# A change to a kernel

A Trainium2 kernel in raw Bass. Each change is traced through the code before it is run; then its result is given, and at the end why.

## The inputs

From the reference program:

~~~python
D_MODEL = 1024
BATCH = 1
SEQ = 1024
DEPTH = 1
DEC_BATCH = 8
DEC_SEQ = 4
PAST_LEN = 2048
PAGE_SIZE = 128
EXPAND = 2
D_MIX = EXPAND * D_MODEL
D_ATTN = D_MIX // 2
D_CONV = D_MIX - D_ATTN
HEAD_DIM = 64
N_HEADS = D_ATTN // HEAD_DIM
N_KV = 2
HPG = N_HEADS // N_KV
D_KV = N_KV * HEAD_DIM
BLK = 64
N_SEL = 16
WINDOW = 512
CMP_HID = 2 * HEAD_DIM
CONV_W = 3
N_BUCKETS = 32
MAX_DIST = 128
Q_BLOCK = 128
EPS = 1e-6
NEG = -1e30
PROJ_SIZES = (D_ATTN, D_KV, D_KV, D_KV, D_KV, D_KV, D_KV, 3 * N_HEADS, D_CONV, D_CONV, D_CONV, D_MIX)
D_IN = sum(PROJ_SIZES)
kernel_name = "hymba_nsa_shortconv_adaln_step"
_drawn_inputs = setup_inputs
def setup_inputs(seed: int = 0) -> dict:
    key = jax.random.key(seed)
    ks = jax.random.split(key, 32)
    n_pages = PAST_LEN // PAGE_SIZE
    n_used = DEC_BATCH * n_pages
    n_pool = n_used + n_used // 4
    win_buf = min(WINDOW, PAST_LEN)
    def nrm(k, shape, s=1.0):
        return s * jax.random.normal(k, shape, jnp.float32)
    page_table = jax.random.permutation(ks[0], n_pool)[:n_used].reshape(DEC_BATCH, n_pages).astype(jnp.int32)
    kv_page = (DEPTH, n_pool, PAGE_SIZE, N_KV, HEAD_DIM)
    kv_win = (DEPTH, DEC_BATCH, win_buf, N_KV, HEAD_DIM)
    return {
        "x_prompt": nrm(ks[1], (BATCH, SEQ, D_MODEL)),
        "x_sample": nrm(ks[2], (DEC_BATCH, DEC_SEQ, D_MODEL)),
        "cache_k_cmp": nrm(ks[3], kv_page),
        "cache_v_cmp": nrm(ks[4], kv_page),
        "cache_k_slc": nrm(ks[5], kv_page),
        "cache_v_slc": nrm(ks[6], kv_page),
        "cache_k_win": nrm(ks[7], kv_win),
        "cache_v_win": nrm(ks[8], kv_win),
        "state_conv": nrm(ks[9], (DEPTH, DEC_BATCH, CONV_W - 1, D_CONV)),
        "page_table": page_table,
        "c_prompt": nrm(ks[10], (BATCH, D_MODEL)),
        "c_sample": nrm(ks[11], (DEC_BATCH, D_MODEL)),
        "ada_w": nrm(ks[12], (DEPTH, D_MODEL, 3 * D_MODEL), 0.5 * D_MODEL ** -0.5),
        "ada_b": nrm(ks[13], (DEPTH, 3 * D_MODEL), 0.02),
        "norm_g": 1.0 + nrm(ks[14], (DEPTH, D_MODEL), 0.02),
        "w_in": nrm(ks[15], (DEPTH, D_MODEL, D_IN), D_MODEL ** -0.5),
        "cmp_pe_k": nrm(ks[16], (DEPTH, BLK, HEAD_DIM), 0.1),
        "cmp_w1_k": nrm(ks[17], (DEPTH, BLK * HEAD_DIM, CMP_HID), (BLK * HEAD_DIM) ** -0.5),
        "cmp_w2_k": nrm(ks[18], (DEPTH, CMP_HID, HEAD_DIM), CMP_HID ** -0.5),
        "cmp_pe_v": nrm(ks[19], (DEPTH, BLK, HEAD_DIM), 0.1),
        "cmp_w1_v": nrm(ks[20], (DEPTH, BLK * HEAD_DIM, CMP_HID), (BLK * HEAD_DIM) ** -0.5),
        "cmp_w2_v": nrm(ks[21], (DEPTH, CMP_HID, HEAD_DIM), CMP_HID ** -0.5),
        "conv_w": nrm(ks[22], (DEPTH, CONV_W, D_CONV), 0.5),
        "w_out": nrm(ks[23], (DEPTH, D_MIX, D_MODEL), D_MIX ** -0.5),
        "rel_bias": nrm(ks[24], (N_BUCKETS, N_HEADS), 0.5),
        "final_g": 1.0 + nrm(ks[25], (D_MODEL,), 0.02),
    }
def setup_inputs(seed=0):
    import zlib
    import numpy as np
    out = dict(_drawn_inputs(seed))
    spreads = {}
    factors = {'cache_k_cmp': 4.714,
     'cache_v_cmp': 3.38,
     'cache_k_slc': 7.066,
     'cache_v_slc': 6.008,
     'cmp_pe_k': 8.0,
     'cmp_pe_v': 8.0,
     'rel_bias': 3.376,
     'final_g': 2.803}
    for name, (base, spread) in spreads.items():
        noise = np.random.default_rng([zlib.crc32(name.encode()), seed]).standard_normal(out[name].shape)
        drawn = base * np.exp(spread * noise) if base else spread * noise
        out[name] = __import__('jax').numpy.asarray(drawn.astype(out[name].dtype))
    for name, factor in factors.items():
        out[name] = (out[name] * factor).astype(out[name].dtype)
    return out
~~~

## The kernel

This version passes the check below. Parts that the changes do not touch are left out, as marked.

~~~python
from contextlib import ExitStack
import concourse.bass as bass
from concourse import mybir
ALU = mybir.AluOpType
ACT = mybir.ActivationFunctionType
AX = mybir.AxisListType
F32 = mybir.dt.float32
F32R = mybir.dt.float32r
I32 = mybir.dt.int32
P = 128
D = 1024
S = 1024
# ... lines 13 to 16 left out
NTT = S // P + 1
CH = TOK // 3
PAST, PAGE, WIN, BLK = 2048, 128, 512, 64
NH, NG, HD = 16, 2, 64
# ... lines 21 to 23 left out
NPB = S // BLK
# ... lines 25 to 37 left out
NPT5 = 8
TILE_ORDER = (0, 2, 4, 6, 7, 5, 3, 1)
NWE = 7
def build(nc: "bass.Bass", x_prompt, x_sample, cache_k_cmp, cache_v_cmp, cache_k_slc, cache_v_slc, cache_k_win,
# ... lines 42 to 49 left out
    def sb(name, shape, dt=F32, cx=None):
        return (cx or ctx).enter_context(nc.sbuf_tensor(name, shape, dt))
    def sem(name):
        return ctx.enter_context(nc.semaphore(name))
    def ext(ap, *dims):
        return bass.AP(ap.tensor, ap.offset, [*[list(x) for x in ap.ap], *[list(x) for x in dims]])
    def flat(ap, off, dims):
        return bass.AP(ap.tensor, off, [list(x) for x in dims])
    def f32(ap):
        return ap.bitcast(F32)
    with ctx:
        PS = ctx.enter_context(nc.psum_tensor("PS", [P, 8, 512], F32))
# ... lines 62 to 67 left out
        ident = sb("ident", [P, P])
# ... lines 69 to 77 left out
        sg = sb("sg", [P, NTT, 3 * NH])
# ... lines 79 to 146 left out
        c4 = ExitStack()
        ksh, ksl, kwh, kwl = (sb(n, [P, NG, S], F32R, c4) for n in ("ksh", "ksl", "kwh", "kwl"))
        pr2 = sb("pr2", [P, 4, S], cx=c4)
        NSEL, NWIN = PAST // P, WIN // P
        kb1 = sb("kb1", [P, NSEL, DKV], cx=c4)
        kwb = [sb(f"kwb{i}", [P, NWIN, DKV], cx=c4) for i in range(2)]
        edge = sb("edge", [P, P], cx=c4)
        edger = sb("edger", [P, P], F32R, c4)
        identr = sb("identr", [P, P], F32R, c4)
        anyc = sb("anyc", [P, 1], cx=c4)
        pr = [sb(f"pr{i}", [P, 4, S], cx=c4) for i in range(2)]
        prc = [sb(f"prc{i}", [P, 4, P], cx=c4) for i in range(3)]
        cs = sb("cs", [P, 4, NPB], cx=c4)
        nm = sb("nm", [P, 3, 8], cx=c4)
        rsum = sb("rsum", [P, 3, 8], cx=c4)
        rrec = sb("rrec", [P, 3, 8], cx=c4)
        rg = sb("rg", [P, 3, 8], cx=c4)
        qb = [sb(f"qb{i}", [P, 4, P], F32R, c4) for i in range(4)]
        pt = [sb(f"ptt{i}", [P, 4, P], cx=c4) for i in range(NPT5)]
        zau = [sb(f"zau{i}", [P, 2, P], cx=c4) for i in range(2)]
        mixs = [sb(f"mixs{i}", [P, 2, P], cx=c4) for i in range(2)]
# ... lines 168 to 174 stand in the diff
        wedge = sb("wedge", [P, TS], cx=c4)
        nb = sb("nb", [P, P], cx=c4)
        nbnew = sb("nbnew", [P, 4, SAMP], cx=c4)
        nbc = sb("nbc", [P, 2], cx=c4)
        gr = sb("gr", [P, 4, 3], cx=c4)
# ... lines 180 to 185 stand in the diff
        woh, wor, wol = {}, {}, {}
        def weights(j, cx=None):
            woh[j] = sb(f"woh{j}", [P, D], F32R, cx)
# ... lines 189 to 197 left out
        kwb.append(sb("kwb2", [P, NWIN, DKV], cx=c5))
# ... lines 199 to 241 left out
        const_ld, c_ld, row_st, rel_ld = sem("const_ld"), sem("c_ld"), sem("row_st"), sem("rel_ld")
        adaw_ld = [sem(f"adaw_ld{i}") for i in range(4)]
        ct_pe, ct_dve, ada_mm, ada_ev, ada_t, ada_col = (sem(n) for n in
            ("ct_pe", "ct_dve", "ada_mm", "ada_ev", "ada_t", "ada_col"))
        x_ld = [sem(f"x_ld{i}") for i in range(2)]
        x_ms, x_act, x_n, x_t, h_ev, h_hi, h_lo = (sem(n) for n in ("x_ms", "x_act", "x_n", "x_t", "h_ev", "h_hi", "h_lo"))
        wk_ld, wk_hi, wk_lo, kv_mm, kv_ev = (sem(n) for n in ("wk_ld", "wk_hi", "wk_lo", "kv_mm", "kv_ev"))
        dch, pch = sem("dch"), sem("pch")
        wr_ld = [sem(f"wr_ld{i}") for i in range(2)]
        w_hi, w_lo, p2_mm = sem("w_hi"), sem("w_lo"), sem("p2_mm")
        p2_ev = [sem(f"p2_ev{i}") for i in range(2)]
        q_hi, y_rdy, tail_rdy, tail_t, tail_ev = (sem(n) for n in
            ("q_hi", "y_rdy", "tail_rdy", "tail_t", "tail_ev"))
        ych_st, zab_st, q_st = sem("ych_st"), sem("zab_st"), sem("q_st")
        tb_mm, tb_ev, tb_rel = sem("tb_mm"), sem("tb_ev"), sem("tb_rel")
        out_st, xz = sem("out_st"), sem("xz")
        nout = [0]
        idx_ld, idx_a, idx_b, kc_st = sem("idx_ld"), sem("idx_a"), sem("idx_b"), sem("kc_st")
        xq_ld = [sem(f"xq_ld{i}") for i in range(4)]
        xp_ld = [sem(f"xp_ld{i}") for i in range(4)]
        w2_ld, x3_t, x3_mm, pe_rdy, hs_rdy, c3_mm, c3_hi, c3_ev = (sem(n) for n in
            ("w2_ld", "x3_t", "x3_mm", "pe_rdy", "hs_rdy", "c3_mm", "c3_hi", "c3_ev"))
# ... lines 264 to 271 stand in the diff
        c5_ld, g_st, gr_ld = sem("c5_ld"), sem("g_st"), sem("gr_ld")
        kg_ld = [sem(f"kg_ld{i}") for i in range(3)]
        vg_ld = [sem(f"vg_ld{i}") for i in range(4)]
        kw_ld = [sem(f"kw_ld{i}") for i in range(3)]
        vw_ld = [sem(f"vw_ld{i}") for i in range(4)]
        q5_rdy, nbn_rdy, t5, ev5, ev5d, pick_mm, pick_rdy, e5c, s5_mm, s5_ev, m5, e5, b5_rd, o5_mm, o5_cp, ot_t, mix5_rdy, mix5_st, kn_t, kn_ev = (
            sem(n) for n in ("q5_rdy nbn_rdy t5 ev5 ev5d pick_mm pick_rdy e5c s5_mm s5_ev m5 e5 b5_rd o5_mm o5_cp ot_t mix5_rdy mix5_st kn_t kn_ev".split()))
        wo_ld = [(x, 128) for x in xp_ld + q_ld]
        mr_ld = [sem(f"mr_ld{i}") for i in range(2)]
        xf_ld = [sem(f"xf_ld{i}") for i in range(2)]
        c6_ld, wo_hi, wo_lo, m_hi, m_lo, y_mm, y_ev, y_sum, y_act, y_ms, y_out, y_st = (
            sem(n) for n in "c6_ld wo_hi wo_lo m_hi m_lo y_mm y_ev y_sum y_act y_ms y_out y_st".split())
# ... lines 284 to 288 left out
        NU = 32
        NI = 2 * NU
        def unit(u):
            return u // 8, TILE_ORDER[u % 8]
        def head_of(u, h):
            return 8 * (h // 2) + 2 * (u // 8) + h % 2
        def pairs(t):
            return t.rearrange("p (g j) -> p g j", g=NG)
        def tiles_of(w):
            i = unit(w // 2)[1]
            return i + 1 if w % 2 == 0 else min(i + 1, 5) + 1
        def keys_of(w):
            k = (tiles_of(w) - w % 2) * P
            return k, {5: [384, 256], 6: [512, 256], 7: [384, 512], 8: [512, 512]}.get(k // P, [k])
        score_bank, score_prior, at, held_by = [], [], 0, {}
        for n in range(4 * NI):
# ... lines 305 to 308 left out
            score_prior.append(max(held_by.get(b, -1) for b in banks))
            held_by.update((b, n) for b in banks)
            at = (at + len(banks)) % 4
        def score_cols(b0, w):
            k, parts = keys_of(w)
# ... lines 314 to 317 left out
        tile0 = [0]
        for w in range(NI):
            tile0.append(tile0[-1] + tiles_of(w))
        def slots(w):
            n = tiles_of(w)
            cuts = [(n * q + 2) // 4 for q in range(5)]
# ... lines 324 to 333 stand in the diff
            return 10 * (b // 2) + 6 * max(0, b // 2 - 1) + 5 * (b % 2) + (5 if win else 4)
        def copied(n):
            return (ev5d if by_dve[n] else ev5), sum(x == by_dve[n] for x in by_dve[:n + 1])
# ... lines 337 to 339 left out
            def link(self, ins):
                self.n += 1
                ins.then_inc(self.s, 1)
                self.eng.wait_ge(self.s, self.n)
# ... lines 344 to 362 left out
        def _(sp):
            sp.dma_start(vrow[0:1, :], c_prompt).then_inc(c_ld, 16)
            sp.dma_start(vrow[1:9, :], c_sample).then_inc(c_ld, 16)
            sp.dma_start(ident[:, :], k_ident).then_inc(const_ld, 16)
# ... lines 367 to 379 left out
            sp.dma_start(rowd, bass.AP(rv.tensor, rv.offset, [list(rv.ap[0]), [0, P], [1, XW]])).then_inc(row_st, 16)
# ... lines 381 to 384 left out
            def load_w(j, kind, first):
# ... lines 386 to 388 left out
                for at, (c0_, w) in zip((0, 64), wcol(j, kind)):
                    sp.dma_start(wr[kind % 2][:, :, at:at + w], w3[:, :, c0_:c0_ + w]).then_inc(wr_ld[kind % 2], 16 if kind in (QQ, ZA) else 16)
# ... lines 391 to 405 left out
            for c, (pe_, w1_, rows_) in enumerate(((cmp_pe_k, cmp_w1_k, p_kc), (cmp_pe_v, cmp_w1_v, p_vc))):
# ... lines 407 to 416 left out
                if c == 0:
                    for a in range(2):
                        for t, src in zip(w2, (cmp_w2_k, cmp_w2_v)):
                            sp.dma_start(t[:, 64 * a:64 * a + 64], src.rearrange("l p c -> (l p) c")).then_inc(w2_ld, 16)
            sp.wait_ge(x3_t, 80)
            sp.dma_start(near[:, :, :], flat(rowd, P - 1, [(XW - 1, P), (P * XW, NH), (1, 2 * P)])).then_inc(c4_ld, 16)
# ... lines 423 to 425 left out
            def load_q(u):
                jp, i = unit(u)
                if u >= 4:
                    sp.wait_ge(s_mm, 8 * (u - 3))
                sp.dma_start(f32(qb[u % 4][:, :, :]), flat(f32(qst), 4 * jp * P * S + i * P, [(S, P), (P * S, 4), (1, P)])).then_inc(q_ld[u % 4], 16)
# ... lines 431 to 437 stand in the diff
                    sp.wait_ge(t5, keys_turned(b - 3, True))
                sp.dma_start(kwb[b % 3][:, :, :], cache_k_win[0, b].rearrange("(p i) g d -> p (i g d)", i=NWIN)).then_inc(kw_ld[b % 3], 16)
            def load_vw(b):
# ... lines 441 to 443 left out
            def load_tables():
# ... lines 445 to 448 left out
                for b2 in range(2):
                    half = slice(64 * b2, 64 * b2 + 64)
                    sp.dma_start(nb[half, :], flat(rowd, P - 1, [(P * XW, NH), (XW - 1, TS), (1, P)])).then_inc(c5_ld, 16)
                    for a in range(2):
                        sp.dma_start(nbc[half, a:a + 1], flat(rowd, XR - 65 + 64 * a, [(P * XW, NH), (XW - 1, TS), (1, 1)]), allow_slow_non_contiguous=True).then_inc(c5_ld, 16)
                for b in range(NB):
                    half = slice(64 * (b % 2), 64 * (b % 2) + 64)
                    for a in range(3):
                        sp.dma_start(gr[half, b // 2, a:a + 1], flat(gated, TS * b * 3 * NH + NH * a, [(1, NH), (3 * NH, TS), (1, 1)]), allow_slow_non_contiguous=True).then_inc(gr_ld, 16)
# ... lines 458 to 460 left out
                for b in range(NB):
                    half = slice(64 * (b % 2), 64 * (b % 2) + 64)
                    sp.dma_start(nbnew[half, b // 2, TS * b:TS * b + TS], flat(rowd, XR, [(P * XW, NH), (XW - 1, TS), (1, TS)])).then_inc(gr_ld, 16)
# ... lines 464 to 468 left out
            for u in range(NU):
                jp, i = unit(u)
                if u + 3 < NU:
                    load_q(u + 3)
                if u + 1 < NU:
# ... lines 474 to 480 stand in the diff
            sp.wait_ge(r_ev, NU)
            sp.wait_ge(pv_mm, tile0[NI])
            wo = w_out.rearrange("l r c -> (l r) c")
# ... lines 484 to 547 left out
        def _(po):
            chain = Chain(po, pch)
            chain.link(po.memset(relx[32:33, :], NEG))
            po.dma_start(relx[0:32, :], rel_bias).then_inc(rel_ld, 16)
            po.dma_start(rel31[:, :], flat(rel_bias, 31 * NH, [(0, 32), (1, NH)])).then_inc(rel_ld, 16)
# ... lines 553 to 579 left out
            def gather_quarter(c, q):
                cache = (cache_k_cmp, cache_v_cmp)[c]
                src = cache.rearrange("l n (e t) g d -> (l n e) (t g d)", e=8)
                for T in range(2):
                    po.indirect_dma_start(xq[q][:, T, :], None, src, bass.IndirectOffsetOnAxis(idxq[:, T, q:q + 1], 0)).then_inc(xq_ld[q], 16)
# ... lines 585 to 626 left out
            for r in range(3):
                ins = po.memset(prc[r][:, :, :], 0.0)
            ins.then_inc(pad0, 1)
            po.wait_ge(sg_rdy, 2)
            po.dma_start(gated, sg[0:SAMP, 8, :]).then_inc(g_st, 16)
# ... lines 632 to 634 left out
            vsrc = cache_v_slc.rearrange("l n (e t) g d -> (l n e) (t g d)", e=8)
            flat2 = lambda t: t[:, :, :].rearrange("p i c -> p (i c)")
            def first(u):
# ... lines 638 to 657 stand in the diff
                po.indirect_dma_start(flat2(kb[b % 3]), None, ksrc, bass.IndirectOffsetOnAxis(idxs[:, b:b + 1], 0)).then_inc(kg_ld[b % 3], 16)
            def gather_v(b):
                if b >= 4:
                    po.wait_ge(o5_mm, b // 2 - 1)
                po.indirect_dma_start(flat2(vb[b % 4]), None, vsrc, bass.IndirectOffsetOnAxis(idxs[:, b:b + 1], 0)).then_inc(vg_ld[b % 4], 16)
# ... lines 663 to 674 stand in the diff
            po.wait_ge(c5_ld, 16 * 11)
            chain.link(po.memset(wtab[:, :, :], 0.0))
            chain.link(po.tensor_tensor(wtab[:, :, 96:128], wtab[:, :, 96:128], nb[:, :].rearrange("p (c i) -> p i c", i=NWIN), ALU.add))
            po.tensor_tensor(wtab[:, :, 0], wtab[:, :, 0], wedge[:, :], ALU.add).then_inc(pad0, 1)
# ... lines 679 to 702 left out
        def _(pe):
# ... lines 704 to 709 left out
            def tables():
                pe.wait_ge(rel_ld, 64)
                pe.wait_ge(tb_rel, 1)
                pe.wait_ge(pch, 1)
# ... lines 714 to 806 left out
            for c in range(2):
                def turn(t):
# ... lines 809 to 818 left out
                    pe.transpose(PS[:, t % 4, 2 * P:3 * P], xpq[q][:, col], ident[:, :]).then_inc(x3_t, 1)
# ... lines 820 to 858 left out
            def scores(w, h):
# ... lines 860 to 863 left out
                if score_prior[n] >= 0:
                    pe.wait_ge(e_done, score_prior[n] + 1)
# ... lines 866 to 868 left out
                k, parts = keys_of(w)
# ... lines 870 to 878 left out
                if w % 2 and h == 3:
                    for hh in range(4):
                        c0_ = 384 + 2 * NPB * hh
# ... lines 882 to 915 stand in the diff
                pe.wait_ge(kt_hi, 2 * w + 2)
                pe.wait_ge(kt_lo, 2 * w + 2)
                for h in range(4):
                    scores(w, h)
            held = []
            for w in range(NI):
# ... lines 922 to 940 stand in the diff
                n = gi[0]
                if n >= 2:
                    pe.wait_ge(*copied(n - 2))
                for q, (k, src) in enumerate(ops):
                    ins = pe.transpose(PS[0:k, 6 + n % 2, q * P:(q + 1) * P], src, ident[:, :])
                ins.then_inc(t5, 1)
                gi[0] += 1
            for a, col in enumerate((C_KS, C_KW)):
                ins = pe.transpose(PS[:, 5, SAMP * a:SAMP * a + SAMP], kvs[0:SAMP, col:col + DKV], ident[0:SAMP, 0:SAMP])
# ... lines 950 to 1012 left out
            def pair_values(pq):
# ... lines 1014 to 1026 left out
                first, last = (0, NSEL + 1, NSEL + NWIN + 2), (NSEL, NSEL + NWIN + 1, NSEL + NWIN + 2)
# ... lines 1028 to 1081 left out
        def _(act):
# ... lines 1083 to 1117 left out
            act.activation(wkh[1][:, :, :], wkr[1][:, :, :], ACT.Copy).then_inc(wk_hi, 1)
# ... lines 1119 to 1124 left out
            def split(j, kind, first):
# ... lines 1126 to 1129 left out
                act.activation(wh[kind % 2][:, :, :], wr[kind % 2][:, :, :], ACT.Copy).then_inc(w_hi, 1)
            def ev(j, kind):
                n = NK * j + kind
                src = PS[:, 3 * (kind % 2):3 * (kind % 2) + 3, 0:CH]
                act.wait_ge(p2_mm, n + 1)
                v = lambda t: t[:, 0:TOK].rearrange("p (a b) -> p a b", a=3)
                if kind == CC:
                    if j:
                        act.wait_ge(p2_ev[1], 3 * j - 2)
                    act.activation(v(cct), src, ACT.Copy).then_inc(p2_ev[0], 1)
                elif kind == ZC:
                    if j:
                        act.wait_ge(y_rdy, j)
                    act.activation(v(zt), src, ACT.Silu).then_inc(p2_ev[1], 1)
                elif kind == ZA:
                    if j:
                        act.wait_ge(zab_st, 16 * j)
                    act.activation(v(zab), src, ACT.Silu).then_inc(p2_ev[0], 1)
                elif kind == QQ:
                    if j:
                        act.wait_ge(q_st, 64 * j)
                    act.activation(v(qhi), src, ACT.Copy, scale=-0.125).then_inc(q_hi, 1)
# ... lines 1152 to 1162 left out
            act.activation(sg[:, 0:8, :], kvt[:, 0:8, C_G:C_G + 3 * NH], ACT.Sigmoid).then_inc(sg_rdy, 1)
            act.activation(sg[0:SAMP, 8, :], kvs[0:SAMP, C_G:C_G + 3 * NH], ACT.Sigmoid).then_inc(sg_rdy, 1)
            for c in range(2):
# ... lines 1166 to 1180 left out
                if c == 0:
                    act.wait_ge(c3_mm, 1)
                    act.activation(kcp[:, :, 0:NPB], PS[:, 7, 0:2 * NPB].rearrange("p (g n) -> p g n", g=NG), ACT.Copy).then_inc(c3_hi, 1)
                else:
                    act.wait_ge(c3_mm, 2)
                    act.wait_ge(pad0, 1)
                    act.activation(vcp[0:NPB, :, 0:64], PS[0:NPB, 4, 0:P].rearrange("p (g d) -> p g d", g=NG), ACT.Copy).then_inc(c3_hi, 1)
            act.wait_ge(c3_mm, 2)
            act.wait_ge(c4_ld, 48)
            four_heads = near[:, :, :].rearrange("p (g j) c -> p g j c", g=NG)
            act.activation(identr[:, :], ident[:, :], ACT.Copy).then_inc(nr_rdy, 1)
            act.activation(edger[:, :], edge[:, :], ACT.Copy, scale=-1.0).then_inc(nr_rdy, 1)
            act.activation(four_heads[:, :, 0:2, :], four_heads[:, :, 0:2, :], ACT.Copy, scale=-1.0).then_inc(nr_rdy, 1)
            def keys_high(a):
                kh = (ksh, kwh)[a]
                for half in range(2):
                    act.wait_ge(kt_t, 2 * a + half + 1)
                    for g in range(NG):
                        for r in range(2):
                            ins = act.activation(kh[64 * r:64 * r + 64, g, 512 * half:512 * half + 512], PS[64 * g:64 * g + 64, 4 * a + half, :], ACT.Copy)
                    ins.then_inc(kt_hi, 1)
            def exps(w, h):
                n, u = 4 * w + h, w // 2
# ... lines 1204 to 1210 stand in the diff
            def exp_first(u):
                w, i = 2 * u + 1, unit(u)[1]
# ... lines 1213 to 1230 stand in the diff
                    exps(w, h)
# ... lines 1232 to 1252 stand in the diff
            def copy_group(dst, k=P, m=4):
                n = gi[0]
                act.wait_ge(t5, n + 1)
                act.activation(dst, PS[0:k, 6 + n % 2, 0:m * P].rearrange("p (a c) -> p a c", a=m), ACT.Copy).then_inc(ev5, 1)
                gi[0] += 1
            def wo_high(j):
                act.wait_ge(*wo_landed(j))
                act.activation(woh[j][:, :], wor[j][:, :], ACT.Copy).then_inc(wo_hi, 1)
# ... lines 1261 to 1286 left out
            def mix_high(tt, halves=(0, 1)):
                n = rows_of(tt)
                for a in halves:
# ... lines 1290 to 1293 left out
                    act.activation(mh[:, ks, 0:n], mr[:, ks, 0:n], ACT.Copy).then_inc(m_hi, 1)
# ... lines 1295 to 1326 left out
        def _(dve):
            chain = Chain(dve, dch)
# ... lines 1329 to 1359 left out
            for tt in range(NTT):
# ... lines 1361 to 1380 left out
                else:
                    for k in range(KC):
                        src = PS[:, bank + k // 4, P * (k % 4):P * (k % 4) + P]
# ... lines 1384 to 1403 left out
            def ev(j, kind):
                n = NK * j + kind
                src = PS[:, 3 * (kind % 2):3 * (kind % 2) + 3, 0:CH]
# ... lines 1407 to 1425 left out
                elif kind == BC:
                    dve.wait_ge(p2_mm, n + 1)
                    dve.tensor_tensor(v(yy), src, v(yy), ALU.mult).then_inc(p2_ev[0], 1)
                    dve.wait_ge(p2_ev[0], 3 * j + 2)
                elif kind == ZC:
# ... lines 1431 to 1433 left out
                    dve.tensor_tensor(ych[:, :], yy[:, :], zt[:, :], ALU.mult).then_inc(y_rdy, 1)
                    dve.wait_ge(tail_t, j + 1)
                    dve.tensor_copy(tailr[:, j * P:(j + 1) * P], PS[0:18, 6, 0:P]).then_inc(tail_ev, 1)
                elif kind == QQ:
# ... lines 1438 to 1441 left out
                    dve.scalar_tensor_tensor(v(qlo), src, -0.125, f32(v(qhi)), ALU.mult, ALU.subtract).then_inc(p2_ev[1], 1)
# ... lines 1443 to 1446 left out
            for j in range(8):
# ... lines 1448 to 1452 left out
                if j == 1:
                    dve.wait_ge(ada_mm, 2 * KC)
                    dve.wait_ge(c_ld, 48)
                    for c in range(4):
                        at = slice(256 * c, 256 * c + 256)
                        dve.tensor_tensor(gate[:, at], PS[32 * c:32 * c + 9, 7, 0:256], gate[:, at], ALU.add).then_inc(ada_ev, 1)
# ... lines 1459 to 1461 left out
            for c in range(2):
# ... lines 1463 to 1472 left out
                if c == 0:
# ... lines 1474 to 1476 left out
                    dve.tensor_tensor(kcp[:, :, NPB:2 * NPB], PS[:, 7, 0:2 * NPB].rearrange("p (g n) -> p g n", g=NG), f32(kcp[:, :, 0:NPB]), ALU.subtract).then_inc(c3_ev, 1)
# ... lines 1478 to 1486 left out
            def keys_low(a):
                kh, kl = ((ksh, ksl), (kwh, kwl))[a]
                for half in range(2):
                    dve.wait_ge(kt_hi, 2 * a + half + 1)
                    cols = slice(512 * half, 512 * half + 512)
                    for g in range(NG):
# ... lines 1493 to 1499 left out
            for g in range(NG):
                half = slice(64 * g, 64 * g + 64)
                ins = dve.tensor_copy(qbd[half, :, 32 * g:32 * g + 32].rearrange("p b (j t) -> p b j t", t=TS),
                                      qs[half, :, :].rearrange("p j (b t) -> p b j t", t=TS))
            ins.then_inc(q5_rdy, 1)
            def maxima(w, h):
# ... lines 1506 to 1515 stand in the diff
                if both:
                    if u:
                        dve.wait_ge(ec_done, u)
                    dve.tensor_reduce(cs[:, :, :], PS[:, b0 + 1, 384:512].rearrange("p (h a n) -> p h n a", h=4, a=2), AX.X, ALU.add).then_inc(dch, 1)
                    chain.n += 1
# ... lines 1521 to 1524 left out
                dve.tensor_tensor_reduce(cols[:, far:k], cols[:, far:k], near[:, head_of(u, h), 2 * P - (k - far):2 * P], 1.0,
                                         low if far else 3.0e38, ALU.add, ALU.min, low).then_inc(m_rdy, 1)
                if both:
                    dve.wait_ge(dch, chain.n)
                    m0, head = max(0, 2 * i - 2), head_of(u, 0)
                    cb = 2 * i + 2 - m0
                    row = tcmp[:, 2 * i - m0 + 1, head:head + 1]
                    tab = bass.AP(row.tensor, row.offset, [list(row.ap[0]), [8, NG], [1, 2], [-NH, cb]])
                    late = cs[:, :, m0:m0 + cb].rearrange("p (g j) n -> p g j n", g=NG)
# ... lines 1534 to 1548 stand in the diff
                    link(dve.tensor_scalar(rrec[:, r, 4:8], rrec[:, r, 4:8], anyc[:, :], None, ALU.mult))
# ... lines 1550 to 1566 stand in the diff
                if w == 0:
                    keys_low(1)
                    factors(0)
                    dve.wait_ge(nr_rdy, 4)
# ... lines 1571 to 1587 stand in the diff
            dve.wait_ge(c5_ld, 16 * 11)
            dve.wait_ge(gr_ld, 16 * 32)
            def wo_low(j):
                dve.wait_ge(wo_hi, j + 1)
                dve.tensor_tensor(wol[j][:, :], wor[j][:, :], f32(woh[j][:, :]), ALU.subtract).then_inc(wo_lo, 1)
            def choose():
# ... lines 1594 to 1597 left out
                link(dve.tensor_tensor(cm[:, :, 30:32], cm[:, :, 30:32], bass.AP(v.tensor, v.offset, [list(v.ap[0]), [0, 4], [1, 2]]), ALU.add))
                link(dve.tensor_reduce(rc5[:, 0, :], cm[:, :, :], AX.X, ALU.max))
                dve.tensor_tensor(cm[:, :, :], cm[:, :, :], ext(rc5[:, 0, :], (0, NSB)), ALU.subtract).then_inc(pick_rdy, 1)
                dve.wait_ge(e5c, 1)
                link(dve.tensor_reduce(rc5[:, 0, :], cm[:, :, :], AX.X, ALU.add))
                link(dve.reciprocal(rc5[:, 1, :], rc5[:, 0, :]))
                dve.tensor_tensor(pn[:, :, :], cm[:, :, :], ext(rc5[:, 1, :], (0, NSB)), ALU.mult).then_inc(pick_rdy, 1)
# ... lines 1605 to 1615 left out
                dve.tensor_scalar(out64[0:64, :], rank[0:64, :], 14.5, NEG, ALU.is_ge, ALU.mult).then_inc(pick_rdy, 1)
# ... lines 1617 to 1619 left out
            def pair_rows(pq):
# ... lines 1621 to 1636 left out
                dve.tensor_scalar(n5[:, r, 2:4], n5[:, r, 0:2], -1.0, None, ALU.mult).then_inc(m5, 1)
            def combine(pq):
# ... lines 1639 to 1644 left out
                dve.scalar_tensor_tensor(o5[:, :], PS[:, 5, 3 * P:4 * P], gr[:, pq, 0:1], o5[:, :], ALU.mult, ALU.add).then_inc(o5_cp, 1)
                dve.wait_ge(o5_cp, pq + 1)
                dve.sem_inc(b5_rd, 1)
            def gate_rows(pq):
                dve.wait_ge(ot_t, pq + 1)
                for g in range(NG):
                    half = slice(64 * g, 64 * g + 64)
                    for b2 in range(2):
                        b = 2 * pq + b2
                        c0_ = 256 + 64 * b2 + 32 * g
# ... lines 1655 to 1779 left out
~~~

## The check

Each version is built for the chip and then run in the instruction-level simulator with its race detector on. The run must end, and the outputs must be finite and agree with the reference within bounds. A version can fail by a data race, a semaphore race, a deadlock, NaN or inf, wrong values, a read of memory that it has not written, or a refusal by the build. The simulator fills memory that was never written with NaN and refuses most reads of bytes that still belong to an earlier tile. The race detector takes semaphore waits and drains, with what follows from them, as order. Queue order serves between TensorE's matmuls and transposes, except in the row-tile case below; on another engine it does not order a compute instruction's write after an earlier compute instruction's read, whatever the distance. It also counts as data races, when nothing orders them, two engines on one PSUM bank and 32-partition quadrant, reads included; two matmuls from different row tiles of one tiling mode into one bank and quadrant; and two Pool instructions in which different Q7 cores both read or both write the same 16 partitions, the cores being counted from each operand's start partition. A wait on an engine's compute instruction covers its earlier compute instructions. Most reads of SBUF or PSUM bytes last written under another tensor's name are refused, padding included.

## Change 1, to the kernel above

~~~diff
--- before.py
+++ after.py
@@ -168,7 +168,8 @@
         pr.append(pr2)
         near = sb("near", [P, NH, 2 * P], cx=c4)
         xq[0] = near[:, :, :].rearrange("p (a b) c -> p a (b c)", a=2)
-        sb("apart", [P, 536], cx=c4)
+        fac = sb("fac", [P, 2, 2, P], cx=c4)
+        sb("apart", [P, 24], cx=c4)
         before = sb("before", [P, NSB, NSB], cx=c4)[0:64, :, :]
         spread = sb("spread", [P, 4, P], cx=c4)[0:64, :, :]
         grp = sb("grp", [P, 112], cx=c4)
@@ -180,6 +181,8 @@
         zas = sb("zas", [P, 8, SAMP], cx=c4)
         qbd = sb("qbd", [P, NB, 64], cx=c4)
         kb0 = sb("kb0", [P, NSEL, DKV], cx=c4)
+        wide = sb("wide", [P, 2, 2, P], cx=c4)
+        ow = sb("ow", [P, 2, P], cx=c4)
         c4.close()
         cV.close()
         mix5 = sb("mix5", [P, 8, SAMP])
@@ -264,8 +267,8 @@
         xe = [sem(f"xe{i}") for i in range(2)]
         c4_ld, kt_t, kt_hi, kt_lo, nr_rdy, sg_rdy, pad0 = (sem(n) for n in
             ("c4_ld", "kt_t", "kt_hi", "kt_lo", "nr_rdy", "sg_rdy", "pad0"))
-        s_mm, m_rdy, mc_rdy, e_done, ec_done, r_rdy, n_act, n_pool, c_pool, c_rd, t_mm, pt_act, pt_dve, pv_mm, r_ev = (sem(n) for n in
-            ("s_mm", "m_rdy", "mc_rdy", "e_done", "ec_done", "r_rdy", "n_act", "n_pool", "c_pool", "c_rd", "t_mm", "pt_act", "pt_dve", "pv_mm", "r_ev"))
+        s_mm, m_rdy, mc_rdy, e_done, ec_done, r_rdy, sel_ev, mix_rdy, f_rdy, c_pool, c_rd, t_mm, pt_act, pt_dve, pv_mm, r_ev = (sem(n) for n in
+            ("s_mm", "m_rdy", "mc_rdy", "e_done", "ec_done", "r_rdy", "sel_ev", "mix_rdy", "f_rdy", "c_pool", "c_rd", "t_mm", "pt_act", "pt_dve", "pv_mm", "r_ev"))
         q_ld = [sem(f"q_ld{i}") for i in range(4)]
         za_ld = [sem(f"za_ld{i}") for i in range(2)]
         mix_st = [sem(f"mix_st{i}") for i in range(2)]
@@ -324,10 +327,19 @@
             return [range(cuts[q], cuts[q + 1]) for q in range(4)]
         def factors_of(w):
             return w + 1 + w // 2
+        ring0 = [0]
+        for w in range(NI):
+            ring0.append(ring0[-1] + tiles_of(w) + w % 2)
+        def ring(w, t):
+            return ring0[w] + w % 2 + t
         def turn_bank(c):
             return (4, 5, 7)[c % 3]
+        turn_by_dve = [False] * ring0[NI]
+        for w in range(NI):
+            for t in range(tiles_of(w)):
+                turn_by_dve[ring(w, t)] = (tile0[w] + t) % 4 == 1
         def turned(c):
-            return (pt_dve if c % 2 else pt_act), c // 2 + 1
+            return (pt_dve if turn_by_dve[c] else pt_act), sum(x == turn_by_dve[c] for x in turn_by_dve[:c + 1])
         keys_by_dve = [False] * 3 + [True, False] * 3 + [True]
         by_dve = [False] * 26 + keys_by_dve + [False] * 6 + keys_by_dve + [False] * 6 + [False, True] * 3
         def keys_turned(b, win):
@@ -431,7 +443,7 @@
             def load_za(u):
                 jp, i = unit(u)
                 if u >= 2:
-                    sp.wait_ge(r_ev, u - 1)
+                    sp.wait_ge(mix_rdy, u - 1)
                 sp.dma_start(zau[u % 2][:, :, :], zad[2 * jp:2 * jp + 2, :, i * P:(i + 1) * P].rearrange("j p c -> p j c")).then_inc(za_ld[u % 2], 16)
             def load_kw(b):
                 if b >= 3:
@@ -474,7 +486,7 @@
                     load_za(u + 1)
                 if u == 4:
                     load_tables()
-                sp.wait_ge(r_ev, u + 1)
+                sp.wait_ge(mix_rdy, u + 1)
                 sp.dma_start(mixd[2 * jp:2 * jp + 2, :, i * P:(i + 1) * P].rearrange("j p c -> p j c"), mixs[u % 2][:, :, :]).then_inc(mix_st[u % 2], 16)
             sp.wait_ge(mix_st[0], 16 * NU // 2)
             sp.wait_ge(mix_st[1], 16 * NU // 2)
@@ -638,20 +650,32 @@
                 w, i = 2 * u + 1, unit(u)[1]
                 r, n = w % 3, 2 * i + 2
                 if u >= 3:
-                    po.wait_ge(t_mm, tile0[w - 2])
+                    po.wait_ge(t_mm, ring0[w - 2])
                     po.memset(prc[r][:, :, 0:NPB], 0.0)
                 po.wait_ge(c_rd, u + 1)
                 po.tensor_tensor(cs[:, :, 0:n], cs[:, :, 0:n], ext(nm[:, r, 4:8], (0, n)), ALU.subtract).then_inc(mc_rdy, 1)
-            def scale(w):
-                k, r = keys_of(w)[0], w % 3
+            def scale_first(u):
+                r, n = (2 * u + 1) % 3, 2 * unit(u)[1] + 2
+                po.wait_ge(r_rdy, factors_of(2 * u + 1) + 1)
+                po.tensor_tensor(prc[r][:, :, 0:n], prc[r][:, :, 0:n], ext(rg[:, r, 4:8], (0, n)), ALU.mult).then_inc(c_pool, 1)
+            def widen(w):
+                u = w // 2
+                i, c0_, a = unit(u)[1], head_of(u, 0), 1 + w % 2
                 po.wait_ge(r_rdy, factors_of(w))
-                for h in range(2):
-                    ins = po.tensor_scalar(pr[r][:, h, 0:k], pr[r][:, h, 0:k], rg[:, r, h:h + 1], None, ALU.mult)
-                ins.then_inc(n_pool, 1)
-                if w % 2:
-                    n = 2 * unit(w // 2)[1] + 2
-                    po.wait_ge(r_rdy, factors_of(w) + 1)
-                    po.tensor_tensor(prc[r][:, :, 0:n], prc[r][:, :, 0:n], ext(rg[:, r, 4:8], (0, n)), ALU.mult).then_inc(c_pool, 1)
+                if u:
+                    po.wait_ge(t_mm, ring0[2 * u - 1] + 1)
+                x, y = rrec[:, w % 3, 0:1], sg[:, i, NH * a + c0_:NH * a + c0_ + 1]
+                po.tensor_tensor(wide[:, w % 2, :, :].rearrange("p j (g d) -> p j g d", g=NG),
+                                 bass.AP(x.tensor, x.offset, [list(x.ap[0]), [1, 2], [2, NG], [0, HD]]),
+                                 bass.AP(y.tensor, y.offset, [list(y.ap[0]), [1, 2], [8, NG], [0, HD]]), ALU.mult).then_inc(f_rdy, 1)
+            def gate_o(u):
+                m = mixs[u % 2]
+                po.wait_ge(r_ev, u + 1)
+                po.tensor_tensor(m[:, :, :], m[:, :, :], ow[:, :, :], ALU.add).then_inc(pch, 1)
+                chain.n += 1
+                po.wait_ge(za_ld[u % 2], 16 * (u // 2 + 1))
+                po.wait_ge(pch, chain.n)
+                po.tensor_tensor(m[:, :, :], m[:, :, :], zau[u % 2][:, :, :], ALU.mult).then_inc(mix_rdy, 1)
             def gather_k(b):
                 if b >= 3:
                     po.wait_ge(t5, keys_turned(b - 3, False))
@@ -663,12 +687,16 @@
             gather_k(0)
             gather_k(1)
             first(0)
-            scale(0)
-            for w in range(NI):
-                if w + 1 < NI:
-                    scale(w + 1)
-                if w % 2 and w + 2 < NI:
-                    first(w // 2 + 1)
+            widen(0)
+            for u in range(NU):
+                widen(2 * u + 1)
+                if u:
+                    gate_o(u - 1)
+                scale_first(u)
+                if u + 1 < NU:
+                    widen(2 * u + 2)
+                    first(u + 1)
+            gate_o(NU - 1)
             po.wait_ge(r_ev, NU)
             po.wait_ge(pv_mm, tile0[NI])
             gather_k(2)
@@ -882,34 +910,46 @@
                         ins = pe.matmul(PS[:, b0 + 1, c0_:c0_ + 2 * NPB], qb[u % 4][:, hh, :], kcp[:, hh // 2, :], start=True, stop=True)
                 ins.then_inc(s_mm, 1)
             def turn_p(w, t):
-                tc = tile0[w] + t
+                c = ring(w, t)
                 if t == 0:
-                    pe.wait_ge(n_act, w + 1)
-                    pe.wait_ge(n_pool, w + 1)
+                    pe.wait_ge(e_done, 4 * w + 4)
                 if w % 2 and t == tiles_of(w) - 1:
                     pe.wait_ge(c_pool, w // 2 + 1)
-                if tc >= 3:
-                    pe.wait_ge(*turned(tc - 3))
+                if c >= 3:
+                    pe.wait_ge(*turned(c - 3))
                 for h in range(4):
                     cmp_ = w % 2 and t == tiles_of(w) - 1
                     src = prc[w % 3][:, h, :] if cmp_ else pr[w % 3][:, h, t * P:(t + 1) * P]
-                    ins = pe.transpose(PS[:, turn_bank(tc), h * P:(h + 1) * P], src, ident[:, :])
+                    ins = pe.transpose(PS[:, turn_bank(c), h * P:(h + 1) * P], src, ident[:, :])
+                ins.then_inc(t_mm, 1)
+            def turn_factors(u):
+                c = ring0[2 * u + 1]
+                pe.wait_ge(f_rdy, 2 * u + 2)
+                if c >= 3:
+                    pe.wait_ge(*turned(c - 3))
+                for a in range(2):
+                    for j in range(2):
+                        ins = pe.transpose(PS[:, turn_bank(c), P * (2 * a + j):P * (2 * a + j) + P], wide[:, a, j, :], ident[:, :])
                 ins.then_inc(t_mm, 1)
             def values(w, t):
                 tc, u = tile0[w] + t, w // 2
                 i = unit(u)[1]
-                pe.wait_ge(*turned(tc))
-                first, last = w % 2 == 0 and t == 0, w % 2 == 1 and t == tiles_of(w) - 1
-                if first and u:
+                pe.wait_ge(*turned(ring(w, t)))
+                cmp_ = w % 2 == 1 and t == tiles_of(w) - 1
+                if w % 2 == 0 and t == 0 and u:
                     pe.wait_ge(r_ev, u)
+                if w % 2 and t == 0:
+                    pe.wait_ge(sel_ev, u + 1)
+                a = 2 * P if w % 2 and not cmp_ else 0
+                first, last = t == 0 or cmp_, t == tiles_of(w) - 1 - w % 2 or cmp_
                 for g in range(NG):
-                    if last:
+                    if cmp_:
                         v = vcp[:, g, :]
                     elif w % 2:
                         v = kvt[:, max(0, i - 4) + t, C_VW + HD * g:C_VW + HD * g + HD]
                     else:
                         v = kvt[:, t, C_VS + HD * g:C_VS + HD * g + HD]
-                    ins = pe.matmul(PS[64 * g:64 * g + 64, 6, 0:2 * P], v, pt[tc % NPT5][:, 2 * g:2 * g + 2, :].rearrange("p j c -> p (j c)"), start=first, stop=last)
+                    ins = pe.matmul(PS[64 * g:64 * g + 64, 6, a:a + 2 * P], v, pt[tc % NPT5][:, 2 * g:2 * g + 2, :].rearrange("p j c -> p (j c)"), start=first, stop=last)
                 ins.then_inc(pv_mm, 1)
             pe.wait_ge(nr_rdy, 2)
             for w in range(2):
@@ -922,19 +962,21 @@
                 for h, part in enumerate(slots(w)):
                     if w + 2 < NI:
                         scores(w + 2, h)
+                    if w % 2 and h == 0:
+                        turn_factors(w // 2)
                     for t in part:
                         turn_p(w, t)
                         held.append((w, t))
-                    old = [x for x in held if x[0] < w - w % 2]
-                    go = len(old) if w % 2 == 0 and h < 2 else len(held) - 1 if len(held) >= 5 else 0
+                    old = [x for x in held if x[0] < w]
+                    go = len(old) if h < 2 else len(held) - 1 if len(held) >= 5 else 0
                     for x in held[:go]:
                         values(*x)
                     held = held[go:]
             for x in held:
                 values(*x)
-            pe.wait_ge(r_ev, NU)
-            pe.wait_ge(*turned(tile0[NI] - 1))
-            pe.wait_ge(*turned(tile0[NI] - 2))
+            pe.wait_ge(mix_rdy, NU)
+            pe.wait_ge(*turned(ring0[NI] - 1))
+            pe.wait_ge(*turned(ring0[NI] - 2))
             pe.wait_ge(c5_ld, 16 * 11)
             gi = [0]
             def group(ops):
@@ -1204,7 +1246,7 @@
                 i = unit(u)[1]
                 act.wait_ge(m_rdy, n + 1)
                 if h == 0 and w >= 3:
-                    act.wait_ge(t_mm, tile0[w - 2])
+                    act.wait_ge(t_mm, ring0[w - 2])
                 k, parts = keys_of(w)
                 b0, r = score_bank[n], w % 3
                 act.activation(pr[r][:, h, 0:k], score_cols(b0, w), ACT.Exp, scale=-1.0, bias=nm[:, r, h:h + 1], accum_out=rsum[:, r, h:h + 1]).then_inc(e_done, 1)
@@ -1213,18 +1255,18 @@
                 r = w % 3
                 act.wait_ge(mc_rdy, u + 1)
                 act.activation(prc[r][:, :, 0:2 * i + 2], cs[:, :, 0:2 * i + 2], ACT.Exp, scale=-1.0).then_inc(ec_done, 1)
-            def scale(w, h):
-                k, r = keys_of(w)[0], w % 3
-                act.wait_ge(r_rdy, factors_of(w))
-                ins = act.activation(pr[r][:, h, 0:k], pr[r][:, h, 0:k], ACT.Copy, scale=rg[:, r, h:h + 1])
-                if h == 3:
-                    ins.then_inc(n_act, 1)
+            def copy_factors(u):
+                c = ring0[2 * u + 1]
+                act.wait_ge(t_mm, c + 1)
+                if u:
+                    act.wait_ge(r_ev, u)
+                act.activation(fac[:, :, :, :].rearrange("p a j c -> p (a j c)"), PS[:, turn_bank(c), :], ACT.Copy).then_inc(pt_act, 1)
             def copy_p(w, t):
-                tc = tile0[w] + t
-                act.wait_ge(t_mm, tc + 1)
+                tc, c = tile0[w] + t, ring(w, t)
+                act.wait_ge(t_mm, c + 1)
                 if tc >= NPT5:
                     act.wait_ge(pv_mm, tc - NPT5 + 1)
-                act.activation(pt[tc % NPT5][:, :, :], PS[:, turn_bank(tc), :].rearrange("p (h c) -> p h c", h=4), ACT.Copy).then_inc(pt_act, 1)
+                act.activation(pt[tc % NPT5][:, :, :], PS[:, turn_bank(c), :].rearrange("p (h c) -> p h c", h=4), ACT.Copy).then_inc(pt_act, 1)
             keys_high(0)
             for w in range(2):
                 for h in range(4):
@@ -1232,21 +1274,17 @@
                 if w == 0:
                     keys_high(1)
                     act.activation(four_heads[:, :, 2:8, :], four_heads[:, :, 2:8, :], ACT.Copy, scale=-1.0).then_inc(nr_rdy, 1)
-            scale(0, 2)
-            scale(0, 3)
             for w in range(NI):
                 for h, part in enumerate(slots(w)):
                     if w % 2 == 0 and h == 1:
                         exp_first(w // 2)
+                    if w % 2 and h == 0:
+                        copy_factors(w // 2)
                     for t in part:
-                        if (tile0[w] + t) % 2 == 0:
+                        if not turn_by_dve[ring(w, t)]:
                             copy_p(w, t)
-                    if w + 1 < NI and h == 1:
-                        scale(w + 1, 2)
                     if w + 2 < NI:
                         exps(w + 2, h)
-                    if w + 1 < NI and h == 1:
-                        scale(w + 1, 3)
             act.wait_ge(kn_t, 1)
             act.activation(knt[:, :, :], PS[:, 5, 0:2 * SAMP].rearrange("p (a c) -> p a c", a=2), ACT.Copy).then_inc(kn_ev, 1)
             gi = [0]
@@ -1506,10 +1544,6 @@
                 n, u = 4 * w + h, w // 2
                 i = unit(u)[1]
                 dve.wait_ge(s_mm, n + 1)
-                if h == 0 and w >= 3:
-                    dve.wait_ge(n_act, w - 2)
-                    dve.wait_ge(n_pool, w - 2)
-                    dve.wait_ge(c_pool, (w - 2) // 2)
                 k, parts = keys_of(w)
                 b0, r = score_bank[n], w % 3
                 both = w % 2 and h == 3
@@ -1534,15 +1568,16 @@
                     link(dve.tensor_tensor(late, late, tab, ALU.subtract))
                     dve.tensor_reduce(nm[:, r, 4:8], cs[:, :, 0:2 * i + 2], AX.X, ALU.min).then_inc(c_rd, 1)
             def factors(w):
-                i, c0_ = unit(w // 2)[1], head_of(w // 2, 0)
-                sgh = lambda k: sg[:, i, NH * k:NH * k + NH].rearrange("p (g j) -> p g j", g=NG)[:, :, c0_:c0_ + 2]
                 dve.wait_ge(e_done, 4 * w + 4)
+                if w >= 3:
+                    dve.wait_ge(f_rdy, w - 2)
                 r = w % 3
-                link(dve.reciprocal(rrec[:, r, 0:4], rsum[:, r, 0:4]))
-                dve.tensor_tensor(pairs(rg[:, r, 0:4]), pairs(rrec[:, r, 0:4]), sgh(2 if w % 2 else 1), ALU.mult).then_inc(r_rdy, 1)
+                dve.reciprocal(rrec[:, r, 0:4], rsum[:, r, 0:4]).then_inc(r_rdy, 1)
             def first_factors(u):
                 i, c0_, r = unit(u)[1], head_of(u, 0), (2 * u + 1) % 3
                 dve.wait_ge(ec_done, u + 1)
+                if u >= 3:
+                    dve.wait_ge(c_pool, u - 2)
                 link(dve.tensor_reduce(rsum[:, r, 4:8], prc[r][:, :, 0:2 * i + 2], AX.X, ALU.add))
                 link(dve.reciprocal(rrec[:, r, 4:8], rsum[:, r, 4:8]))
                 if i == 0:
@@ -1550,17 +1585,24 @@
                 dve.tensor_tensor(pairs(rg[:, r, 4:8]), pairs(rrec[:, r, 4:8]),
                                   sg[:, i, 0:NH].rearrange("p (g j) -> p g j", g=NG)[:, :, c0_:c0_ + 2], ALU.mult).then_inc(r_rdy, 1)
             def copy_p(w, t):
-                tc = tile0[w] + t
-                dve.wait_ge(t_mm, tc + 1)
+                tc, c = tile0[w] + t, ring(w, t)
+                dve.wait_ge(t_mm, c + 1)
                 if tc >= NPT5:
                     dve.wait_ge(pv_mm, tc - NPT5 + 1)
-                dve.tensor_copy(pt[tc % NPT5][:, :, :], PS[:, turn_bank(tc), :].rearrange("p (h c) -> p h c", h=4)).then_inc(pt_dve, 1)
-            def gate_o(u):
-                dve.wait_ge(pv_mm, tile0[2 * u + 2])
-                dve.wait_ge(za_ld[u % 2], 16 * (u // 2 + 1))
+                dve.tensor_copy(pt[tc % NPT5][:, :, :], PS[:, turn_bank(c), :].rearrange("p (h c) -> p h c", h=4)).then_inc(pt_dve, 1)
+            def selected_o(u):
+                dve.wait_ge(pv_mm, tile0[2 * u + 1])
+                dve.wait_ge(*turned(ring0[2 * u + 1]))
                 if u >= 2:
                     dve.wait_ge(mix_st[u % 2], 16 * (u // 2))
-                dve.tensor_tensor(mixs[u % 2][:, :, :], PS[:, 6, 0:2 * P].rearrange("p (j c) -> p j c", j=2), zau[u % 2][:, :, :], ALU.mult).then_inc(r_ev, 1)
+                dve.tensor_tensor(mixs[u % 2][:, :, :], PS[:, 6, 0:2 * P].rearrange("p (j c) -> p j c", j=2), fac[:, 0, :, :], ALU.mult).then_inc(sel_ev, 1)
+            def near_o(u):
+                dve.wait_ge(pv_mm, tile0[2 * u + 2])
+                if u:
+                    dve.wait_ge(mix_rdy, u)
+                link(dve.tensor_tensor(ow[:, :, :], PS[:, 6, 2 * P:4 * P].rearrange("p (j c) -> p j c", j=2), fac[:, 1, :, :], ALU.mult))
+                dve.wait_ge(sel_ev, u + 1)
+                dve.tensor_tensor(mixs[u % 2][:, :, :], PS[:, 6, 0:2 * P].rearrange("p (j c) -> p j c", j=2), mixs[u % 2][:, :, :], ALU.add).then_inc(r_ev, 1)
             for w in range(2):
                 for h in range(4):
                     maxima(w, h)
@@ -1571,17 +1613,19 @@
             for w in range(NI):
                 for h, part in enumerate(slots(w)):
                     if h == 1 and w % 2 == 0 and w:
-                        gate_o(w // 2 - 1)
+                        near_o(w // 2 - 1)
                     if w + 2 < NI:
                         maxima(w + 2, h)
                     for t in part:
-                        if (tile0[w] + t) % 2:
+                        if turn_by_dve[ring(w, t)]:
                             copy_p(w, t)
                     if w + 1 < NI and h == 0:
                         factors(w + 1)
                     if w % 2 == 0 and h == 1:
                         first_factors(w // 2)
-            gate_o(NU - 1)
+                    if w % 2 and h == 1:
+                        selected_o(w // 2)
+            near_o(NU - 1)
             dve.wait_ge(pv_mm, tile0[NI])
             dve.wait_ge(mix_st[0], 16 * NU // 2)
             dve.wait_ge(mix_st[1], 16 * NU // 2)
~~~

### Trace

1. The hunks in order.
- `apart` shrinks from 536 to 24 words per partition and `fac` (2·2·128 = 512 words) takes the difference.
- `wide` (2 KiB) and `ow` (1 KiB) are added after `kb0`.
- `n_act` and `n_pool` go. `sel_ev`, `mix_rdy` and `f_rdy` come, one semaphore more.
- `ring0`, `ring` and `turn_by_dve` give a turning index with one extra entry per odd w. `turned` counts by list.
- SP: `load_za` and the `mixd` store wait on `mix_rdy`.
- Pool: `scale` becomes `scale_first`, `widen` and `gate_o`, in a new order.
- PE: `turn_p` is re-indexed, `turn_factors` is new, and `values` splits bank 6 into columns 0:256 and 256:512. The flush rule and tail waits change.
- ACT: `scale` goes, `copy_factors` comes, `copy_p` is re-indexed.
- DVE: `maxima` loses three waits, `factors` keeps only the reciprocal, and `selected_o` and `near_o` replace `gate_o`.

2. Space and addresses. 512 + 24 = 536, so nothing after `fac` moves. `wide` and `ow` come last in c4, so no earlier c4 address moves either. The peak may grow 3 KiB; the total cannot be formed from the printed lines. `fac` is first written by `copy_factors(0)`, `wide` by `widen(0)`, `ow` by `near_o(0)`, each before its reader.

3. Turning index. Say tiles_of(0)=1 and tiles_of(1)=2 (i=0). Then ring0 = 0, 1, 4. Tile (0,0) is c=0, the factors are c=1 = `ring0[1]`, and tiles (1,0) and (1,1) are c=2 and 3. Unit 1 has i=2: w=2 has 3 tiles, c=4..6; w=3 has factors at 7, tiles 8..11. PE issues `turn_factors` at h=0 before any `turn_p` of odd w, so `t_mm` reaches c+1 in order. ACT issues `copy_factors` before its tiles at h=0. Factor entries stay False in `turn_by_dve`, so `pt_act` counts them. Banks go by c%3 and each reuse waits `turned(c - 3)`. That closes bank reuse.

4. Does the factor algebra fit the output layout? `wide[:, w % 2, j, (g d)]` takes rrec at j+2g, which is head slot h=2g+j, times `sg` at `NH*a+c0_ + j + 8g`, with a=1 for even w and 2 for odd, the removed `sgh` choice. The transpose of `wide[:, a, j, :]`, where a is now `w % 2`, puts rows g·64+d at columns `P*(2a+j)`. PV output rows are 64g+d and its columns are (j c). These agree. The operands are SBUF only, legal for Pool; three free dims also appear in the printed `late`/`tab` operation.

5. Bank 6. The selected group starts at (2u,0) and stops at its last tile. Window starts at (2u+1,0) in columns 256:512 with `start=True`. The Trainium skill's PSUM page says this clears bits, not data, over the whole bank on those quadrants; the selected group is already complete. The compressed tile uses columns 0:256 with start and stop, overwriting the selected sum. Has the sum been read? `if w % 2 and t == 0: pe.wait_ge(sel_ev, u + 1)` stands before. Its start clears the window bits after the window's last tile, t = tiles_of−2. The window sum survives.

6. Do DVE and PE ever meet in bank 6? `selected_o(u)` waits `pv_mm` at `tile0[2u+1]`, and the next write waits `sel_ev`. `near_o(u)` waits `tile0[2u+2]`, and the next write waits `r_ev`. No overlap.

7. Reuse of the new buffers.
- `wide`: `widen(w)` waits `ring0[2u-1]+1`, exactly `turn_factors(u-1)`.
- `fac`: `copy_factors(u)` waits `r_ev` u, after both readings.
- `ow`: `near_o(u)` waits `mix_rdy` u, after `gate_o(u-1)`.
- `mixs`: `selected_o` waits `mix_st` 16·(u//2), the store of u−2, itself behind `mix_rdy`.
- `zau`: `load_za(u)` waits `mix_rdy` u−1, after `gate_o(u-2)`.
- Within `gate_o`, the add completes by `pch` before the multiply, and both start at partition 0.
- Within `near_o`, `mixs` is reread after `sel_ev`.

8. Does dropping three waits from `maxima` expose `nm`? Its columns 0:4 are read by `exps(w-3, h)`. `maxima` waits `s_mm`, and `scores(w,h)` waited `e_done` for the previous bank holder. There are four banks in rotation, one of which a two-bank score may skip, so that holder is at most six scores back, later than the twelve-back reader. Columns 4:8 were read by Pool `first(u-3)`; the printed `ec_done` u wait implies its `mc_rdy`. Closed.

9. `rsum`, `rrec`, `rg`. `exps(w)` rewrites `rsum` after `m_rdy`, whose DVE producer follows `factors(w-3)`. `factors(w)` waits `f_rdy` w−2, i.e. `widen(w-3)`. `first_factors(u)` waits `c_pool` u−2, i.e. `scale_first(u-3)`. `r_rdy` runs 1, 2, 3, 4 for factors 0, 1, first 0, factors 2, and `factors_of` gives 1, 2, 4. `sg` is covered by Pool's `sg_rdy` 2.

10. `pr` and `prc`. `turn_p` waits `e_done` 4w+4, covering all four heads. `exps(w,0)` waits `ring0[w-2]`, all turns of w−3. `prc[r]` recurs six w later, and its memset waits `ring0[w-2]`. `scale_first` works after the DVE sum through `r_rdy`, and PE reads it after `c_pool`.

11. Deadlock, trip u=1, w=2 and 3. At w=2, h=0 PE flushes all values of w=1, so `near_o(0)` at DVE h=1 can run. Pool waits for it in `gate_o(0)` after `widen(3)`, whose `factors(3)` was issued by DVE at h=0. `scale_first(1)` then needs `first_factors(1)`, issued after `near_o(0)`. At w=3, h=0 PE takes `turn_factors(1)` (`f_rdy` 4) and flushes w=2. DVE at h=1 runs `selected_o(1)`, needing that flush and ACT's h=0 `copy_factors(1)`, which needs `r_ev` 1, already issued. No values of w=3 are issued before h=2, so the wait on `sel_ev` does not block PE turns that `selected_o` needs.

12. Could the eight `pt` slots stall? With 8 tiles the slots are 2 each: held is 2, 4, then 6 at h=2, cut to 1, then 3. The next w adds at most 2 before the flush. Held never reaches 8, so `pv_mm` tc−7 is always issued in time. SP's store of u−2 needs only `gate_o(u-2)` and earlier scores; lines of `load_tables` are left out.

13. The tail. `near_o(31)` feeds `gate_o(31)`, then `mix_rdy` 32. PE waits it; the last two turns may both be ACT's, but every `values` already waited for its copy, DVE's included. DVE and SP wait all `mix_st`. Pool itself waits only `r_ev` and `pv_mm` before `gather_k(2)`, so its last reads of `ow`, `zau` and `mixs` are not waited on there. If `kb[2]` shares those bytes, that is a race. The c5 layout is left out, so this stays a residual risk, not a finding.

14. Weighing: no printed line shows a certain fault. The riskiest new access is the compressed tile overwriting the selected sum in bank 6, closed by the `sel_ev` wait. Remaining risks are the unseen c5 aliasing at the tail (a race) and the 3 KiB of space. The forecast is a pass.

Verdict before the run: it passes the check (chance of passing: 79 in 100).

### Result

The version passed the check. It also gave the right result on a Trainium2 chip.

## Why change 1 passed

A near version failed with a data race:

~~~text
PsumBankConflict: PSUM bank conflict (core 0): DVE READ(PS) and the earlier PE WRITE(PS) both use PSUM bank 6, partitions 0-31, and nothing orders them: the earlier instruction is PE instruction #4831 and engine DVE is only synchronized with PE instructions through #4815.
Prior Instruction I-6922 :  PE Matmult wait:S[pt_act]>=16 out=[dt.float32@PS_set+3328:[[4096, 64], [1, 256]]] in=[dt.float32@ptt0_set:[[512, 128], [1, 256]], dt.float32@kvt_set+1456:[[6528, 128], [1, 64]]] start_tensor_calc=False stop_tensor_calc=False tile_size=(128, 64) tile_position=(0, 0) 
[cut]
~~~

From that version to this one:

~~~diff
--- before.py
+++ after.py
@@ -939,5 +939,5 @@
                 if w % 2 == 0 and t == 0 and u:
                     pe.wait_ge(r_ev, u)
-                if cmp_:
+                if w % 2 and t == 0:
                     pe.wait_ge(sel_ev, u + 1)
                 a = 2 * P if w % 2 and not cmp_ else 0
@@ -1615,6 +1615,4 @@
                     if h == 1 and w % 2 == 0 and w:
                         near_o(w // 2 - 1)
-                    if h == 2 and w % 2:
-                        selected_o(w // 2)
                     if w + 2 < NI:
                         maxima(w + 2, h)
@@ -1626,4 +1624,6 @@
                     if w % 2 == 0 and h == 1:
                         first_factors(w // 2)
+                    if w % 2 and h == 1:
+                        selected_o(w // 2)
             near_o(NU - 1)
             dve.wait_ge(pv_mm, tile0[NI])
~~~

Bank 6 is where it could most easily have broken. `selected_o` reads columns 0:256 on DVE while PE next writes the window group into columns 256:512 of the same bank. The columns are disjoint, but the message counts a bank conflict per bank and partition group, and the Trainium skill's PSUM page likewise says to guard by bank × quadrant, not by address. `if w % 2 and t == 0: pe.wait_ge(sel_ev, u + 1)` keeps every window write behind that read.

The near version waited only `if cmp_:`, so only the compressed tile was held back. Its message shows a Matmult into `PS_set+3328`. That is 6·512 + 256, the window columns, with start false and `wait:S[pt_act]>=16`. Recounted, this fits w=5, t=1: tile 16, slot `ptt0`, ring index 19, twenty entries less four DVE copies. The DVE reader is not named; it is likely `selected_o(2)`. Its wait, `pv_mm` at `tile0[2u+1]`, reaches only the selected tiles.

Moving `selected_o` from the start of h=2 to the end of h=1 changes nothing on DVE: for odd w no other DVE instruction is issued between those two points. The wait is therefore the only difference that counts. On the other side, `values` of the next unit waits `r_ev`, which covers both reads in `near_o`.

The trace in hindsight. The forecast was right. Step 6 decided it: it asked whether DVE and PE meet in bank 6 and closed both sides with `sel_ev` and `r_ev`.

Step 13 is false in part: "its last reads of `ow`, `zau` and `mixs` are not waited on there". The last read of `ow` is the add in `gate_o`, and `po.wait_ge(pch, chain.n)` waits for it; only the final multiply, which reads `mixs` and `zau`, is left unwaited.

Step 14 names the compressed tile as the riskiest access; the near version guarded that one and failed on a window tile.

Steps 2 and 13 rested on left-out lines for space and the c5 layout. The build settles space; the simulator run found no race at the tail. Chip ordering there rests on the unseen layout.

To carry over. When one PSUM bank is split by columns so that DVE reads one accumulation group while PE starts another, check that the wait stands before the first matmul into any column of that bank, not only before the one that overwrites the columns being read.
